# A change to a kernel

A Trainium2 kernel in raw Bass for eight cores. Each change is traced through the code before it is run; then its result is given, and at the end why.

## The inputs

From the reference program:

~~~python
D_MODEL = 1024
BATCH = 8
SEQ = 2048
DEPTH = 1
DEC_BATCH = 16
DEC_SEQ = 2048
HEAD_DIM = 64
N_HEADS_A = 8
N_HEADS_B = 8
WIDTH_A = N_HEADS_A * HEAD_DIM
WIDTH_B = N_HEADS_B * HEAD_DIM
DILATED_PATTERNS = ((128, 1), (512, 4), (2048, 16))
ROPE_THETA = 500000.0
ROPE_DIM = HEAD_DIM // 4
GRID_W = 64
NA_ROWS_MAX = 8
NA_COLS = 16
NA_COL_BLOCK = NA_COLS
NA_COL_SPAN = 2 * NA_COLS
RPB_ROWS = 2 * NA_ROWS_MAX - 1
RPB_COLS = 2 * NA_COLS - 1
D_FF = 2816
CONV_W = 3
EPS = 1e-6
NEG_INF = -1e30
IN_SPLITS = (WIDTH_A, 2 * WIDTH_A, 3 * WIDTH_A, 3 * WIDTH_A + WIDTH_B,
             3 * WIDTH_A + 2 * WIDTH_B, 3 * WIDTH_A + 3 * WIDTH_B, 3 * WIDTH_A + 3 * WIDTH_B + D_MODEL)
IN_COLS = 3 * WIDTH_A + 3 * WIDTH_B + 2 * D_MODEL
def setup_inputs(seed: int = 0) -> dict:
    key = jax.random.key(seed)
    ks = jax.random.split(key, 20)
    D, L = D_MODEL, DEPTH
    def nrm(k, shape, scale):
        return jax.random.normal(k, shape, jnp.float32) * scale
    return {
        "x_prompt": nrm(ks[0], (BATCH, SEQ, D), 1.0),
        "x_sample": nrm(ks[1], (DEC_BATCH, DEC_SEQ, D), 1.0),
        "c_prompt": nrm(ks[2], (BATCH, D), 1.0),
        "c_sample": nrm(ks[3], (DEC_BATCH, D), 1.0),
        "w_ada": nrm(ks[4], (L, D, 6 * D), 0.5 * D ** -0.5),
        "b_ada": nrm(ks[5], (L, 6 * D), 0.02),
        "g_mix_pre": 1.0 + nrm(ks[6], (L, D), 0.05),
        "g_mix_post": 1.0 + nrm(ks[7], (L, D), 0.05),
        "g_ffn_pre": 1.0 + nrm(ks[8], (L, D), 0.05),
        "g_ffn_post": 1.0 + nrm(ks[9], (L, D), 0.05),
        "w_in": nrm(ks[10], (L, D, IN_COLS), D ** -0.5),
        "rpb": nrm(ks[11], (L, N_HEADS_B, RPB_ROWS, RPB_COLS), 0.1),
        "w_branch_a": nrm(ks[12], (L, WIDTH_A, D), WIDTH_A ** -0.5),
        "w_branch_b": nrm(ks[13], (L, WIDTH_B, D), WIDTH_B ** -0.5),
        "w_out": nrm(ks[14], (L, D, D), D ** -0.5),
        "w_up": nrm(ks[15], (L, D, 2 * D_FF), D ** -0.5),
        "conv_w": nrm(ks[16], (L, CONV_W, 2 * D_FF), CONV_W ** -0.5),
        "conv_b": nrm(ks[17], (L, 2 * D_FF), 0.02),
        "w_down": nrm(ks[18], (L, D_FF, D), D_FF ** -0.5),
    }
~~~

## The kernel

This version passes the check below. Parts that the changes do not touch are left out, as marked.

~~~python
import contextlib
import numpy as np
import concourse.bass as bass
import concourse.mybir as mybir
from concourse.bass_utils import run_bass_kernel_spmd
F32 = mybir.dt.float32
BF16 = mybir.dt.bfloat16
AF = mybir.ActivationFunctionType
ALU = mybir.AluOpType
S = 2048
D = 1024
NSEQ = 3
# ... lines 13 to 15 left out
def _rope_tables():
    half = 8
# ... lines 18 to 38 left out
    at, rows, cols, ok, n = {}, [], [], [], 0
# ... lines 40 to 65 left out
        self.at = {}
    def put(self, key, bank, tells=True):
        self.at[key] = (bank, self.count[bank])
# ... lines 69 to 105 left out
    return groups
GROUPS = (b_groups(), a_groups())
# ... lines 108 to 116 stand in the diff
PROJ_BANKS = (6, 7, 2, 3, 4, 5, 0, 1)
MOD_PLACES = {("qk", 0): 4, ("head", 0, 1): 5, ("head", 0, 3): 6, ("head", 0, 5): 7, ("head", 0, 7): 8, ("qk", 1): 9, ("v", 1): 10, ("head", 1, 0): 11, ("head", 1, 2): 12}
QK_ORDER = ([(hp, qk) for hp in range(4) for qk in range(2)], [(hp, qk) for qk in (1, 0) for hp in range(4)])
ROT_Q = 8
def group_index(s, mixer, n):
    return s * 8 * (NG[0] + NG[1]) + mixer * 8 * NG[0] + n
def mod_fills(s, place):
    ch = MOD_PLACES.get(place) if s == 0 else None
    return [] if ch is None else [("modT", ch - 1)] * (ch > 4) + [("mod", ch)] * (ch < 12)
def plan():
    F = Fills()
    for ch in range(4):
# ... lines 129 to 132 left out
    for s in range(NSEQ):
        for mixer in range(2):
# ... lines 135 to 170 left out
        for tcn in range(5):
            for what, c in merge_fills(tcn) if tcn < 4 else ():
                F.put((what, s, tcn, c), n % 8)
                n += 1
                if tcn > 0 and what == "gb":
                    for kind, tt in MERGE_TAIL.get(c, ()):
# ... lines 177 to 182 left out
            for q in range(16):
                F.put(("ln", s + 1, 0, q), 6 + q % 2)
# ... lines 185 to 192 stand in the diff
        return 1
    k = n % 2
# ... lines 195 to 198 left out
def build():
    nc = bass.Bass("TRN2", target_bir_lowering=False)
    def dram(name, shape, kind="ExternalInput", dtype=F32):
        return nc.dram_tensor(name, shape, dtype, kind=kind)
    x_d = dram("x", [NSEQ, S, D])
    y_d = dram("y", [NSEQ, S, D], "ExternalOutput")
    consts_d = dram("consts", [128, NCC])
    sp_d = dram("sp", [128, NSP])
    G_d = dram("G", [8, 128, NTB])
    wada_d = dram("w_ada", [12, 128, 4096])
    wqkv_d = dram("w_qkv", [2, 128, 12288])
    wgate_d = dram("w_gate", [8, 128, 2048])
    wab_d = dram("w_ab", [128, 8192])
    wout_d = dram("w_out", [128, 8192])
    wup_d = dram("w_up", [22, 128, 2048])
    wdn_d = dram("w_down", [128, 22 * D])
# ... lines 215 to 220 stand in the diff
    identb = A("identb", [128, 128], BF16)
    identf = A("identf", [128, 128], F32)
# ... lines 223 to 225 left out
    stat = A("stat", [128, 64], F32)
# ... lines 227 to 230 left out
    def at(name, off, shape, dt):
        return nc.alloc_sbuf_tensor_at(name, shape, dt, offset=ARENA + off)
    hT = at("hT", 0, [128, 8 * S], BF16)
    att = [at("att_b", 32768, [128, 4 * S], BF16), at("att_a", 49152, [128, 4 * S], BF16)]
    qt = [[at("q%d%s" % (hp, "eo"[e]), 65536 + 8192 * hp + 4096 * e, [128, S], BF16) for e in range(2)] for hp in range(4)]
    kt = [at("k%d" % hp, 98304 + 4096 * hp, [128, S], BF16) for hp in range(4)]
    vb = at("v_b", 114688, [128, 4 * 16 * 192], BF16)
    v16 = at("v_far", 114688, [128, 16 * 768], BF16)
    k1 = at("k_near", 192512, [128, S], BF16)
    k4 = [at("k_mid0", 188416, [128, S], BF16), at("k_mid1", 196608, [128, S], BF16)]
    vrow = at("v_rows_b", 139264, [128, 3072], BF16)
    wv = [at("w_v_b", 32768, [128, 4096], BF16), at("w_v_a", 139264, [128, 4096], BF16)]
# ... lines 243 to 250 stand in the diff
    ropt = [at("rot_product%d" % i, 180224 + 4096 * i, [128, S // 2], F32) for i in range(2)]
    csb = at("cos_sin", 188416, [128, 2 * S], BF16)
# ... lines 253 to 257 left out
    wab = at("w_ab", 65536, [128, 8192], BF16)
    GW_AT = (81920, 86016, 98304, 102400, 106496, 114688, 118784, 122880)
# ... lines 260 to 269 stand in the diff
    wup = [at("w_up%d" % i, 32768 + 4096 * i, [128, 2048], BF16) for i in range(3)]
    g2t = at("g2", 180224, [128, D], F32)
# ... lines 272 to 281 left out
    def bank(b, c0=0, n=512, p0=0, np_=128):
        return PS[p0:p0 + np_, b * 512 + c0:b * 512 + c0 + n]
    def bankap(b, off, dims, p0=0, np_=128):
        return bass.AP(PS, p0 * 4096 + b * 512 + off, [[4096, np_]] + [list(x) for x in dims])
    def tap(t, row, off, dims, p0=0, np_=128):
        return bass.AP(t, p0 * row + off, [[row, np_]] + [list(x) for x in dims])
    F = plan()
    st = contextlib.ExitStack()
    sem = lambda name: st.enter_context(nc.semaphore(name))
    s_full = [sem("bank%d_full" % b) for b in range(8)]
    s_free = [sem("bank%d_free" % b) for b in range(8)]
    def full(key):
        return s_full[F[key][0]], F["told", key] + 1
    def freed(key):
        b, g = F[key]
        return s_free[b], g + 1
    COMPUTE = ("pe", "act", "dve")
    s_bar = {e: sem("stage_end_" + e) for e in COMPUTE}
    s_cst, s_cstb, s_eps, s_silu = sem("consts_loaded"), sem("consts_bf16_loaded"), sem("eps_ready"), sem("silu_ready")
    s_ada, s_adal = [sem("w_ada_loaded%d" % i) for i in range(4)], [sem("w_ada_late_loaded%d" % i) for i in range(2)]
    s_col, s_parst = sem("mod_col_ready"), [sem("par_stored%d" % i) for i in range(2)]
    s_ab1, s_g1, s_g2 = sem("a1_b1_loaded"), sem("g1_a2_b2_loaded"), sem("g2_loaded")
    s_x0, s_xn, s_xm = [sem("x_first_loaded%d" % i) for i in range(16)], sem("x_next_loaded"), [sem("x_merge_loaded%d" % i) for i in range(6)]
    s_lsq, s_lrms, s_lrstd, s_lmul, s_hb = sem("ln_squares"), sem("ln_rms"), sem("ln_rstd"), sem("ln_scaled"), sem("h_rows_ready")
    s_tabm, s_tabg, s_tabo, s_tabst, s_tab = sem("limits_loaded"), [sem("bias_loaded%d" % i) for i in range(2)], sem("table_ready"), sem("table_stored"), [sem("table_loaded%d" % i) for i in range(2)]
    s_wv, s_wqk = [sem("w_v_b_loaded"), sem("w_v_a_loaded")], sem("w_qk_loaded")
# ... lines 308 to 316 stand in the diff
    s_x1st, s_xf = [sem("x1_stored%d" % i) for i in range(6)], [sem("x1_loaded%d" % i) for i in range(2)]
    s_upv, s_ctr, s_right = sem("up_ready"), sem("conv_centre"), sem("conv_done")
    s_gelu, s_gT = sem("gelu_ready"), sem("gT_ready")
    s_wup, s_wdn0, s_wdn1 = [sem("w_up_loaded%d" % i) for i in range(3)], sem("w_down_loaded0"), sem("w_down_loaded1")
    s_dn, s_y = sem("down_ready"), [sem("y_stored%d" % i) for i in range(2)]
    def barrier(eng, name, n):
        if name in s_bar:
            eng.drain().then_inc(s_bar[name], 1)
        for e in COMPUTE:
            if e != name:
                eng.wait_ge(s_bar[e], n)
    def wait_x1_stored(eng, s):
        for i in range(6):
            eng.wait_ge(s_x1st[i], 16 * xm_count(s, 12 + i if i < 4 else 6 + i))
    def ln_index(s, which, q):
        return (2 * s + which) * 16 + q
    def x_tile(s, q):
# ... lines 334 to 339 stand in the diff
        return bass.AP(d, (part * NSEQ + s) * D, [[0, 128], [1, D]])
    def pe_mod(pe, ch):
# ... lines 342 to 347 left out
        if g:
            pe.wait_ge(s_free[b], g)
        for sub in range(4):
            for k in range(8):
                i = pe.matmul(bank(b, sub * 3, 3), lhsT=w[:, k * 512 + sub * 128:k * 512 + sub * 128 + 128], rhs=silub[:, k * 3:k * 3 + 3],
                              start=(k == 0), stop=(k == 7), skip_group_check=True)
        i.then_inc(s_full[b], 1)
    def pe_modT(pe, ch):
        b, g = F["modT", ch]
        pe.wait_ge(s_col, ch + 1)
        if g:
            pe.wait_ge(s_free[b], g)
        pe.transpose(out=bank(b, 0, 128, 0, 12), in_=colb[ch % 2][:], identity=identf[:]).then_inc(s_full[b], 1)
    def pe_mod_place(pe, s, place):
        for what, ch in mod_fills(s, place):
# ... lines 363 to 366 left out
    def pe_ln(pe, s, which, q):
# ... lines 368 to 370 left out
        if g:
            pe.wait_ge(s_free[b], g)
# ... lines 373 to 375 left out
    def pe_v(pe, s, mixer):
        pe.wait_ge(s_wv[mixer], 16 * (s + 1))
        for r in range(16):
# ... lines 379 to 381 left out
            if g:
                pe.wait_ge(s_free[b], g)
# ... lines 384 to 388 left out
    def pe_qk(pe, s, mixer):
        pe.wait_ge(s_wqk, 16 * (2 * s + mixer + 1))
        for hp, qk in QK_ORDER[mixer]:
            for tcn in range(4):
                b, g = F["qk", s, mixer, hp, qk, tcn]
                if g:
                    pe.wait_ge(s_free[b], g)
# ... lines 396 to 402 left out
    def pe_rot(pe, s, qk):
        pe.wait_ge(s_ra[qk], (128, 64)[qk] * (s + 1))
        for c in range(4):
            b, g = F["rot", s, qk, c]
            if g:
                pe.wait_ge(s_free[b], g)
            pe.matmul(bank(b), lhsT=swapb[:], rhs=ra[qk][:, c * 512:(c + 1) * 512], start=True, stop=True).then_inc(s_full[b], 1)
    def pe_scores(pe, s, mixer, n):
        h, i = n // NG[mixer], n % NG[mixer]
        hp, e = h // 2, h % 2
        b, g = F["sc", s, mixer, n]
        pe.wait_ge(s_free[b], g)
# ... lines 415 to 421 stand in the diff
            pe.matmul(bank(b, col, nq), lhsT=keys[:, block * 128:(block + 1) * 128], rhs=tap(qt[hp][e], S, *queries), start=True, stop=False, skip_group_check=True)
            add = tap(band, 640, m0, mdims) if mixer else tap(tabs[h % 2], NTB, m0, mdims)
            mm = pe.matmul(bank(b, col, nq), lhsT=identb[:], rhs=add, start=False, stop=True, skip_group_check=True)
            col += nq
        mm.then_inc(s_full[b], 1)
    def pe_weighted(pe, s, mixer, n, touched):
        h, i = n // NG[mixer], n % NG[mixer]
        hp, e = h // 2, h % 2
        pe.wait_ge(*freed(("sc", s, mixer, n)))
        if mixer == 0 and e == 0 and i == 0:
            pe.wait_ge(s_vb[hp], 16 * (s + 1))
        if mixer == 1 and e == 0:
            order, _, block = GROUPS[1][i][0][:3]
            if i == FIRST[1]:
                pe.wait_ge(s_va[hp % 2], 16 * (s * 2 + hp // 2 + 1))
# ... lines 437 to 440 left out
        for order, _, block, queries, nq, mask, pieces in GROUPS[mixer][i]:
            v = (v16, v1[hp % 2], v4[hp % 2])[order] if mixer else vb
            row, v0 = (3072, block * 192) if order else (12288, block * 768 + hp * 192) if mixer else (12288, (hp * 16 + block) * 192)
            for b, p0, np_, (o0, odims) in pieces:
                first = b not in touched
                if first:
                    touched.add(b)
                    pe.wait_ge(s_free[b], F["acc", s, mixer, h, b][1])
# ... lines 449 to 451 left out
        mm.then_inc(s_pv, 1)
    def pe_mixer(pe, s, mixer):
# ... lines 454 to 459 left out
        for hp in range(4):
            for tcn in range(4):
                pe.wait_ge(*freed(("qk", s, mixer, hp, 0, tcn)))
                pe.wait_ge(*freed(("qk", s, mixer, hp, 1, tcn)))
        if mixer == 0:
            pe.wait_ge(s_pad, 10 * s + 9)
        else:
            pe.wait_ge(s_rotk, 64 * (s + 1))
            pe.wait_ge(s_rotq, 128 * (s + 1))
            for r in range(16):
                pe.wait_ge(*freed(("v", s, 1, r)))
# ... lines 471 to 480 left out
    def pe_wo(pe, s, q):
        tcn, tt = q // 4, q % 4
# ... lines 483 to 486 left out
        for hf in range(2):
            b, g = F["wo", s, q, hf]
            pe.wait_ge(s_free[b], g)
            for k in range(8):
                i = pe.matmul(bank(b), lhsT=mg[tcn % 2][:, k * 512 + tt * 128:k * 512 + tt * 128 + 128], rhs=wout[:, k * D + hf * 512:k * D + hf * 512 + 512],
                              start=(k == 0), stop=(k == 7))
            i.then_inc(s_full[b], 1)
    def pe_merge(pe, s):
        pe.wait_ge(s_wab, 16 * (s + 1))
        for tcn in range(4):
            for what, c in merge_fills(tcn):
                b, g = F[what, s, tcn, c]
                pe.wait_ge(s_free[b], g)
# ... lines 500 to 506 stand in the diff
                else:
                    x = int(what == "gb")
                    if tcn == 0:
                        pe.wait_ge(s_gw[c], 16 * (s + 1))
                    for k in range(8):
                        i = pe.matmul(bank(b), lhsT=gw[c][:, x * 1024 + k * 128:x * 1024 + k * 128 + 128],
                                      rhs=hT[:, k * S + tcn * 512:k * S + tcn * 512 + 512], start=(k == 0), stop=(k == 7))
                i.then_inc(s_full[b], 1)
                if what != "gb":
                    continue
                if tcn > 0:
                    for kind, tt in MERGE_TAIL.get(c, ()):
# ... lines 519 to 526 left out
    def pe_ffn(pe, s):
        for j in range(22):
            u = s * 22 + j
            pe.wait_ge(s_wup[u % 3], 16 * ((u - u % 3) // 3 + 1))
            for half in range(2):
                for c in range(2):
                    if u:
                        pe.wait_ge(s_right, 6 * (u - 1) + 3 * half + 2 * c + 1)
# ... lines 535 to 567 left out
        for ch in range(4):
# ... lines 569 to 592 left out
    def act_ln_square(act, s, which, q):
        n = ln_index(s, which, q)
        c = n % 4
        if which == 1:
            for hf in range(2):
                act.wait_ge(*freed(("wo", s, q, hf)))
# ... lines 599 to 604 left out
        act.activation(out=junk[:], in_=xsrc(s, which, q)[:], func=AF.Square, accum_out=stat[:, c:c + 1]).then_inc(s_lsq, 1)
        act.wait_ge(s_lsq, n + 1)
        act.activation(out=stat[:, 4 + c:5 + c], in_=stat[:, c:c + 1], func=AF.Sqrt, scale=1.0 / D, bias=epsb[:, 0:1]).then_inc(s_lrms, 1)
    def ln_key(n):
        return n // 32, n // 16 % 2, n % 16
    def act_ln_write(act, s, which, q):
        b, _ = F["ln", s, which, q]
        act.wait_ge(*full(("ln", s, which, q)))
        act.activation(out=tap(hT, 8 * S, q * 128, [(S, 8), (1, 128)]), in_=tap(PSh, 8192, b * 1024, [(128, 8), (1, 128)]),
                       func=AF.Identity).then_inc(s_free[b], 1)
    def act_q(act, s, mixer):
        for hp in range(4):
            for tcn in range(4):
# ... lines 618 to 620 left out
                for e in range(2):
# ... lines 622 to 624 left out
                    else:
                        i = act.activation(out=qt[hp][e][64 * e:64 * e + 64, tcn * 512:tcn * 512 + 512], in_=bank(b, 0, 512, 64 * e, 64), func=AF.Identity)
                i.then_inc(s_free[b], 1)
    def act_v(act, s):
        act.wait_ge(s_pad, 10 * s + 10)
        for r in range(16):
            b, _ = F["v", s, 1, r]
            act.wait_ge(*full(("v", s, 1, r)))
            act.activation(out=tap(v16, 12288, r * 768, [(192, 4), (128, 2), (1, 64)]), in_=bankap(b, 0, [(128, 4), (64, 2), (1, 64)]),
                           func=AF.Identity).then_inc(s_free[b], 1)
    def act_exp(act, s, mixer, n):
        b, _ = F["sc", s, mixer, n]
        gi = group_index(s, mixer, n)
        act.wait_ge(*full(("sc", s, mixer, n)))
        if gi >= NEXP:
# ... lines 640 to 658 stand in the diff
            act_modT(act, 8)
            act_v(act, s)
            act_modT(act, 9)
        else:
# ... lines 663 to 680 stand in the diff
            act.wait_ge(s_erstd, n - 3)
        act.activation(out=junk[:], in_=src, func=AF.Square, accum_out=stat[:, c:c + 1]).then_inc(s_esq, 1)
        act.wait_ge(s_esq, n + 1)
        act.activation(out=stat[:, 4 + c:5 + c], in_=stat[:, c:c + 1], func=AF.Sqrt, scale=1.0 / D, bias=epsb[:, 0:1]).then_inc(s_erms, 1)
    def act_wo(act, s, q):
        for hf in range(2):
# ... lines 687 to 693 stand in the diff
                if u >= 2:
                    act.wait_ge(s_mg, u - 1)
                for x, what in enumerate(("ga", "gb")):
                    b, _ = F[what, s, tcn, c]
                    act.wait_ge(*full((what, s, tcn, c)))
                    act.activation(out=sig[(c % 2) * 2 + x][:], in_=bank(b), func=AF.Sigmoid).then_inc(s_free[b], 1)
                if tcn > 0:
                    for kind, tt in MERGE_TAIL.get(c, ()):
# ... lines 702 to 719 left out
        ch = isg * 22 + j
        return [spt[:, o + ch:o + ch + 1] for o in (SP_CW0, SP_CW1, SP_CW2, SP_CB)]
    def act_centre(act, u, half, c):
        w0, w1, w2, cb = convs(u % 22, half)
        t = tg if half else tv[u % 2]
        act.wait_ge(s_upv, 4 * u + 2 * half + c + 1)
        act.activation(out=t[:, c * 1024:(c + 1) * 1024], in_=bank(4 * half + 2 * c, 0, 1024), func=AF.Identity, scale=w1, bias=cb).then_inc(s_ctr, 1)
    def act_gelu(act, u):
        for c, (at_, dims) in enumerate(HALVES):
            act.wait_ge(s_right, 6 * u + 5 + c)
            act.activation(out=tap(tg, S, at_, dims), in_=tap(tg, S, at_, dims), func=AF.Gelu_apprx_tanh).then_inc(s_gelu, 1)
# ... lines 731 to 761 left out
        for ch in range(4):
# ... lines 763 to 798 left out
    def dve_ln(dve, s, which, q):
        n = ln_index(s, which, q)
        c = n % 4
        src = xsrc(s, which, q)
# ... lines 803 to 807 left out
        dve.reciprocal(out=stat[:, 8 + c:9 + c], in_=stat[:, 4 + c:5 + c]).then_inc(s_lrstd, 1)
# ... lines 809 to 812 left out
        dve.scalar_tensor_tensor(out=tmp[:], in0=src[:], scalar=stat[:, 8 + c:9 + c], in1=at_[:], op0=ALU.mult, op1=ALU.mult).then_inc(s_lmul, 1)
        dve.wait_ge(s_lmul, n + 1)
        dve.tensor_tensor(out=hb[n % 2][:], in0=tmp[:], in1=bt_[:], op=ALU.add).then_inc(s_hb, 1)
    def dve_table(dve, h):
# ... lines 817 to 822 left out
        dve.scalar_tensor_tensor(out=tabo[:], in0=tabg[h % 2][:], scalar=8.0, in1=tabm[:], op0=ALU.mult, op1=ALU.min).then_inc(s_tabo, 1)
    def dve_v(dve, s, r):
# ... lines 825 to 827 left out
        if r == 0:
            dve.wait_ge(s_pad, 10 * s + 1)
        if m >= 4:
            dve.wait_ge(s_vst[r % 4], 16 * (m // 4))
        dve.tensor_copy(out=tap(vrow, 3072, r % 4 * 768, [(192, 4), (128, 2), (1, 64)]),
                        in_=bankap(b, 0, [(128, 4), (64, 2), (1, 64)])).then_inc(s_free[b], 1)
    def dve_k(dve, s, mixer):
        for hp in range(4):
            for tcn in range(4):
# ... lines 837 to 843 left out
                i.then_inc(s_free[b], 1)
                if s == 0 and mixer == 0 and tcn == 3:
                    dve_table(dve, 4 + hp)
    def dve_rope(dve, s, qk):
# ... lines 848 to 850 left out
        for c in range(4):
            m = (s * 2 + 1 - qk) * 4 + c
            lo, hi, p0 = c * 512, (c + 1) * 512, c % 2 * 512
# ... lines 854 to 856 left out
            dve.tensor_tensor(out=ropt[0][:, p0:p0 + 512], in0=ra[qk][:, lo:hi], in1=csb[:, lo:hi], op=ALU.mult).then_inc(s_rp1, 1)
            dve.wait_ge(*full(("rot", s, qk, c)))
            dve.tensor_tensor(out=ropt[1][:, p0:p0 + 512], in0=bank(b), in1=csb[:, S + lo:S + hi], op=ALU.mult).then_inc(s_free[b], 1)
            dve.wait_ge(s_rp1, m + 1)
# ... lines 861 to 884 stand in the diff
                dve_v(dve, s, r)
                if s == 0 and r % 4 == 3:
# ... lines 887 to 896 left out
            if s == 0:
                dve_mod(dve, 10)
# ... lines 899 to 911 stand in the diff
        dve.reciprocal(out=stat[:, 8 + c:9 + c], in_=stat[:, 4 + c:5 + c]).then_inc(s_erstd, 1)
        dve.wait_ge(s_erstd, n + 1)
        dve.scalar_tensor_tensor(out=src, in0=src, scalar=stat[:, 8 + c:9 + c], in1=gt[:], op0=ALU.mult, op1=ALU.mult).then_inc(s_en, 1)
        dve.wait_ge(s_en, n + 1)
    def dve_gated(dve, s, tcn, c):
        dve.wait_ge(*freed(("a", s, tcn, c)))
        dve.wait_ge(*freed(("b", s, tcn, c)))
        o = (c % 2) * 2
        dve.tensor_tensor(out=mg[tcn % 2][:, c * 512:(c + 1) * 512], in0=sig[o][:], in1=sig[o + 1][:], op=ALU.add).then_inc(s_mg, 1)
    def dve_merge(dve, s):
        for tcn in range(4):
# ... lines 923 to 928 stand in the diff
                    dve_gate(dve, s, tcn, c, 1)
# ... lines 930 to 936 left out
    def dve_gate(dve, s, tcn, c, x):
        y, g = (("a", "ga"), ("b", "gb"))[x]
        b, _ = F[y, s, tcn, c]
        t = sig[(c % 2) * 2 + x]
        dve.wait_ge(*full((y, s, tcn, c)))
        dve.wait_ge(*freed((g, s, tcn, c)))
        dve.tensor_tensor(out=t[:], in0=bank(b), in1=t[:], op=ALU.mult).then_inc(s_free[b], 1)
    def dve_merge_tail(dve, s, tcn, c):
        for kind, tt in MERGE_TAIL.get(c, ()):
            if kind == "wo":
# ... lines 947 to 952 left out
                for hf in range(2):
                    x1 = xm[q % 6][:, hf * 512:hf * 512 + 512]
                    dve.tensor_tensor(out=x1, in0=bank(b + hf), in1=x1, op=ALU.add).then_inc(s_free[b + hf], 1)
# ... lines 956 to 961 left out
    def dve_taps(dve, u, half):
# ... lines 963 to 967 left out
        dve.wait_ge(s_ctr, 4 * u + 2 * half + 2)
# ... lines 969 to 972 left out
        dve.wait_ge(s_right, 6 * u + 3 * half + 1)
# ... lines 974 to 977 left out
    def dve_ffn(dve, s):
# ... lines 979 to 982 left out
        for q in range(16):
# ... lines 984 to 991 left out
            dve.tensor_tensor(out=xf[q % 2][:], in0=bank(2 * (q % 3), 0, 1024), in1=xf[q % 2][:], op=ALU.add).then_inc(s_y1, 1)
# ... lines 993 to 997 left out
        for ch in range(4):
# ... lines 999 to 1009 left out
    def pool_times(pool, u):
        j = u % 22
        for c, (at_, dims) in enumerate(HALVES):
# ... lines 1013 to 1018 stand in the diff
            pool.wait_ge(s_hb, 16)
        pool.memset(tap(vrow, 3072, 64, [(192, 16), (1, 64)]), 1.0).then_inc(s_pad, 1)
        for hp in range(4):
            for e in range(2):
                pool.wait_ge(s_pad, 10 * s + 1 + 2 * hp + e)
                pool.memset(qt[hp][e][64 - 64 * e:128 - 64 * e, :], 0.0).then_inc(s_pad, 1)
        if s == 0:
            for ch in range(4, 12):
                if ch == 5:
# ... lines 1028 to 1064 stand in the diff
            if 1 <= j < 20:
                pool.wait_ge(s_upv, 4 * u)
# ... lines 1067 to 1080 left out
    def pool_program(pool):
        for t, c0, n in ((identb, C_ID, 128), (band, C_BAND, 640), (swapb, C_SW, 128)):
            pool.dma_start(out=t[:], in_=consts_d.ap()[:, c0:c0 + n]).then_inc(s_cstb, 16)
        for ch in range(4):
# ... lines 1085 to 1089 left out
        for s in range(NSEQ):
            pool_mixers(pool, s)
            pool_attention_a(pool, s)
            pool.wait_ge(s_pv, group_index(s, 1, 8 * NG[1]))
            for c in (5, 6, 7):
                pool.dma_start(out=gw[c][:], in_=wgate_d.ap()[c]).then_inc(s_gw[c], 16)
# ... lines 1096 to 1104 left out
    def sp_start(sp):
        for dst, src in ((identf, consts_d.ap()[:, C_ID:C_ID + 128]), (spt, sp_d.ap())):
            sp.dma_start(out=dst[:], in_=src).then_inc(s_cst, 16)
# ... lines 1108 to 1111 left out
        sp.dma_start(out=tabm[:], in_=consts_d.ap()[:, C_M:C_M + NTB]).then_inc(s_tabm, 16)
        sp.dma_start(out=tabg[0][:], in_=G_d.ap()[0]).then_inc(s_tabg[0], 16)
        sp.wait_ge(s_hb, 16)
        sp.dma_start(out=tabg[1][:], in_=G_d.ap()[1]).then_inc(s_tabg[1], 16)
    def sp_table_out(sp, h):
        sp.wait_ge(s_tabo, h + 1)
        sp.dma_start(out=tab_d.ap()[h], in_=tabo[:]).then_inc(s_tabst, 16)
        if h < 6:
            sp.dma_start(out=tabg[h % 2][:], in_=G_d.ap()[h + 2]).then_inc(s_tabg[h % 2], 16)
    def sp_v_row(sp, s, mixer, r):
        sp.wait_ge(*freed(("v", s, mixer, r)))
# ... lines 1123 to 1128 left out
    def sp_values_b(sp, s):
# ... lines 1130 to 1137 left out
        for hp in range(4):
            sp.dma_start(out=tap(vb, 12288, hp * 3072, [(192, 16), (1, 192)]),
                         in_=bass.AP(v_d, hp * 192, [[768, 128], [128 * 768, 16], [1, 192]])).then_inc(s_vb[hp], 16)
# ... lines 1141 to 1158 stand in the diff
                    sp.wait_ge(*freed(("qk", s, 1, hp, qk, tcn)))
                for rows, src in rotated(hp, qk):
                    sp.dma_start(out=ra[qk][rows], in_=src).then_inc(s_ra[qk], 16)
        for r in range(16):
            sp_v_row(sp, s, 1, r)
            if r in (5, 12):
                qk = int(r == 5)
                sp.wait_ge(s_rp, (s * 2 + 2 - qk) * 4)
                for hp in range(4):
                    for rows, src in rotated(hp, qk):
                        sp.dma_start(out=src, in_=ra[qk][rows]).then_inc(s_rotk if qk else s_rotq, 16)
            if r in (5, 9, 13, 15):
                sp_v_mid(sp, s, 0, r // 4 - (r < 15))
    def rotated(hp, qk):
        if qk:
            return [(slice(hp * 32, hp * 32 + 32), kt[hp][48:80, :])]
        return [(slice(hp * 32 + 16 * e, hp * 32 + 16 * e + 16), qt[hp][e][48 + 16 * e:64 + 16 * e, :]) for e in range(2)]
    def sp_v_mid(sp, s, hp, c):
        if hp == 0:
            sp.wait_ge(s_vsa[c], 64 * (s + 1))
        sp.dma_start(out=tap(v4[hp % 2], 3072, c * 768, [(192, 4), (1, 192)]),
# ... lines 1180 to 1194 stand in the diff
            sp.dma_start(out=t[:], in_=rows_of(par_d, part, s)).then_inc(s_g1, 16)
        for q in range(6):
            sp.dma_start(out=xm[q][:], in_=x_tile(s, q)).then_inc(s_xm[q], 16)
        for q in range(16):
            for hf in range(2):
                sp.wait_ge(*freed(("wo", s, q, hf)))
# ... lines 1201 to 1227 left out
        sp.dma_start(out=y_tile(s, q), in_=xf[q % 2][:]).then_inc(s_y[q % 2], 16)
# ... lines 1229 to 1311 left out
~~~

## The check

Each version is built for the chip and then run in the instruction-level simulator with its race detector on. The run must end, and the outputs must be finite and agree with the reference within bounds. A version can fail by a data race, a semaphore race, a deadlock, NaN or inf, wrong values, a read of memory that it has not written, or a refusal by the build. The simulator fills memory that was never written with NaN and refuses most reads of bytes that still belong to an earlier tile.

## Change 1, to the kernel above

~~~diff
--- before.py
+++ after.py
@@ -108,9 +108,9 @@
 NG = (len(GROUPS[0]), len(GROUPS[1]))
 DONE = [[max(i for i, g in enumerate(groups) if any(piece[0] == b for unit in g for piece in unit[6])) + 1 for b in range(4)] for groups in GROUPS]
 FIRST = [min(i for i, g in enumerate(GROUPS[1]) if g[0][0] == order) for order in range(3)]
-RDEN_AT = ((4, 5, 6, 7), (1, 3, 5, 7))
 LOOK = 3
 NEXP = 6
+ATT_BETWEEN = {7: (1, 2), 8: (3, 4), 9: (5, 6), 10: (7,)}
 DN0 = 16
 NEXT_LN = [(q,) for q in range(10)] + [(10, 11)] + [(q + 1,) for q in range(11, 15)] + [()]
 HALVES = ((0, ((1536, 2), (1, 512))), (512, ((1, 1024),)))
@@ -185,8 +185,8 @@
     return F
 MERGE_TAIL = {1: (("wo", 0),), 2: (("wo", 1),), 3: (("wo", 2),), 4: (("wo", 3), ("ln", 0)), 5: (("ln", 1),), 6: (("ln", 2),), 7: (("ln", 3),)}
 def merge_fills(tcn):
-    start = [("b", 0), ("ga", 0), ("gb", 0), ("b", 1), ("ga", 1), ("gb", 1), ("a", 0), ("a", 1)] if tcn == 0 else []
-    return start + [(what, c) for c in range(2 if start else 0, 8) for what in ("a", "b", "ga", "gb")]
+    start = [("b", 0), ("ga", 0), ("gb", 0), ("b", 1), ("ga", 1), ("gb", 1), ("ga", 2), ("gb", 2), ("a", 0), ("a", 1), ("a", 2), ("b", 2)] if tcn == 0 else []
+    return start + [(what, c) for c in range(3 if start else 0, 8) for what in ("a", "b", "ga", "gb")]
 def merge_tail_fill(F, kind, s, tcn, tt, n):
     if kind == "ln":
         F.put(("ln", s, 1, tcn * 4 + tt), n % 8)
@@ -215,6 +215,7 @@
     x1_d = dram("x1", [16, 128, D], "Internal")
     par_d = dram("par", [6, NSEQ, D], "Internal")
     tab_d = dram("tab", [8, 128, NTB], "Internal", BF16)
+    rden_d = dram("rden_rows", [2, S], "Internal")
     cs_d = dram("cos_sin_rows", [128, 2 * S], "Internal", BF16)
     v_d = dram("v_rows", [2, S, 768], "Internal", BF16)
     A = nc.alloc_sbuf_tensor
@@ -243,8 +244,8 @@
     wqk = at("w_qk", 147456, [128, 8192], BF16)
     v1 = [at("v_near%d" % i, 139264 + 6144 * i, [128, 16 * 192], BF16) for i in range(2)]
     v4 = [at("v_mid%d" % i, 151552 + 6144 * i, [128, 16 * 192], BF16) for i in range(2)]
-    num = [at("num%d" % i, 163840 + 8192 * i, [128, S], F32) for i in range(2)]
-    den = [at("den", 180224, [128, S], F32), at("den_b", 57344, [128, S], F32)]
+    sums = [at("sums%d" % i, off, [128, S], F32) for i, off in enumerate((163840, 172032, 57344))]
+    rdenb = at("rden", 180224, [128, S], F32)
     tabs = [at("table%d" % i, 188416 + 6144 * i, [128, NTB], BF16) for i in range(2)]
     expb = [at("exp%d" % i, 200704 + 1024 * i, [128, 512], BF16) for i in range(NEXP)]
     ra = [at("rot%d" % i, 163840 + 8192 * i, [128, S], BF16) for i in range(2)]
@@ -260,10 +261,10 @@
     gw = [at("w_gate%d" % c, GW_AT[c], [128, 2048], BF16) for c in range(8)]
     wout = at("w_out", 139264, [128, 8192], BF16)
     mg = [at("merged0", 90112, [128, 4096], BF16), at("merged1", 155648, [128, 4096], BF16)]
-    XM_AT = (188416, 192512, 196608, 126976, 131072, 135168)
+    XM_AT = (176128, 180224, 196608, 126976, 131072, 135168)
     xm = [at("x_merge%d" % i, XM_AT[i], [128, D], F32) for i in range(6)]
     g1t, a2t, b2t = [at(n, 163840 + 4096 * i, [128, D], F32) for i, n in enumerate(("g1", "a2", "b2"))]
-    sig = [at("sig%d" % i, 176128 + 2048 * i, [128, 512], F32) for i in range(4)]
+    sig = [at("sig%d" % i, 188416 + 2048 * i, [128, 512], F32) for i in range(4)]
     lnt = [at("ln2_tmp0", 184320, [128, D], F32), at("ln2_tmp1", 110592, [128, D], F32)]
     hb = [at("h_rows%d" % i, 200704 + 2048 * i, [128, D], BF16) for i in range(2)]
     junk = at("squares", 204800, [128, D], BF16)
@@ -308,9 +309,10 @@
     s_pad = sem("zeros_and_ones")
     s_csd, s_cs, s_ra, s_rp1, s_rp, s_rotk, s_rotq = sem("cos_sin_rounded"), sem("cos_sin_loaded"), [sem("rot_loaded%d" % i) for i in range(2)], sem("rope_products"), sem("rope_rows"), sem("rope_k_stored"), sem("rope_q_stored")
     s_vst, s_vsa = [sem("v_row_stored%d" % i) for i in range(4)], [sem("v_rows_a_stored%d" % i) for i in range(4)]
-    s_vb, s_va, s_kc = [sem("v_b_loaded%d" % i) for i in range(4)], [sem("v_near_loaded%d" % i) for i in range(2)], sem("k_reordered")
+    s_vb, s_va, s_kc = [sem("v_b_loaded%d" % i) for i in range(4)], [sem("v_near_loaded%d" % i) for i in range(2)], [sem("k_mid_reordered"), sem("k_near_reordered")]
     s_vm = [[sem("v_mid%d_loaded%d" % (c, i)) for c in range(4)] for i in range(2)]
-    s_pv, s_ln, s_rden, s_att = sem("pv_done"), sem("log_den"), sem("rden_ready"), sem("att_written")
+    s_pv, s_att, s_attl = sem("pv_done"), sem("att_written"), sem("att_last_written")
+    s_drow, s_rrow, s_rst, s_rden = sem("den_row_gathered"), sem("den_row_inverted"), sem("rden_row_stored"), [sem("rden_spread%d" % e) for e in range(2)]
     s_wab, s_gw, s_wo = sem("w_ab_loaded"), [sem("w_gate_loaded%d" % c) for c in range(8)], sem("w_out_loaded")
     s_sig, s_mul, s_mg = sem("sigmoid_ready"), sem("gated"), sem("merged_ready")
     s_esq, s_erms, s_erstd, s_en, s_y1 = sem("res_squares"), sem("res_rms"), sem("res_rstd"), sem("res_normed"), sem("y_ready")
@@ -334,6 +336,14 @@
         return bass.AP(x_d, (s * S + RES[q]) * D, [[16 * D, 128], [1, D]])
     def y_tile(s, q):
         return bass.AP(y_d, (s * S + RES[q]) * D, [[16 * D, 128], [1, D]])
+    def att_done(s, mixer):
+        return s * 15 + (15 if mixer else 8)
+    def head_index(s, mixer, h):
+        return (s * 2 + mixer) * 8 + h
+    def sums_of(s, mixer, h):
+        return sums[h % 3 if s and mixer == 0 else h % 2]
+    def den_row(h):
+        return stat[:, 32 + 16 * (h % 2):48 + 16 * (h % 2)]
     def xsrc(s, which, q):
         return xm[q % 6] if which else x0[q] if s == 0 else xn
     def rows_of(d, part, s):
@@ -415,7 +425,7 @@
         if mixer == 0 and i == 0:
             pe.wait_ge(s_tab[h % 2], 16 * (s * 4 + h // 2 + 1))
         if mixer == 1 and e == 0 and i in FIRST[1:]:
-            pe.wait_ge(s_kc, (s * 4 + hp) * 2 + 3 - FIRST.index(i))
+            pe.wait_ge(s_kc[FIRST.index(i) == 1], s * 4 + hp + 1)
         col = 0
         for order, block, _, queries, nq, (m0, mdims), pieces in GROUPS[mixer][i]:
             keys = (kt[hp], k1, k4[hp % 2])[order]
@@ -500,7 +510,9 @@
                 if what in ("a", "b"):
                     x = int(what == "b")
                     if tcn == c == 0:
-                        pe.wait_ge(s_att, (s * 2 + 2 - x) * 4)
+                        pe.wait_ge(s_att, att_done(s, 1 - x))
+                        if x == 0:
+                            pe.wait_ge(s_attl, s + 1)
                     for k in range(4):
                         i = pe.matmul(bank(b), lhsT=wab[:, x * 4096 + k * D + c * 128:x * 4096 + k * D + c * 128 + 128],
                                       rhs=att[1 - x][:, k * S + tcn * 512:k * S + tcn * 512 + 512], start=(k == 0), stop=(k == 3))
@@ -640,19 +652,6 @@
             act.wait_ge(s_pv, gi - NEXP + 1)
         col = sum(u[4] for u in GROUPS[mixer][n % NG[mixer]])
         act.activation(out=expb[gi % NEXP][:, 0:col], in_=bank(b, 0, col), func=AF.Exp, scale=0.125).then_inc(s_free[b], 1)
-    def den_slot(s, mixer, hp):
-        return hp % 2 if s and mixer == 0 else 0
-    def act_rden(act, s, mixer, hp, k):
-        p = (s * 2 + mixer) * 4 + hp
-        half = den[den_slot(s, mixer, hp)][:, k % 2 * 1024:k % 2 * 1024 + 1024]
-        if k < 2:
-            for e in range(2):
-                for b in (2 * k, 2 * k + 1) if mixer else range(4):
-                    act.wait_ge(*freed(("acc", s, mixer, 2 * hp + e, b)))
-            act.activation(out=half, in_=half, func=AF.Ln).then_inc(s_ln, 1)
-        else:
-            act.wait_ge(s_ln, 2 * p + k - 1)
-            act.activation(out=half, in_=half, func=AF.Exp, scale=-1.0).then_inc(s_rden, 1)
     def act_mixer(act, s, mixer):
         if mixer == 1 and s == 0:
             act_q(act, s, 1)
@@ -663,18 +662,13 @@
             act_q(act, s, mixer)
             if mixer:
                 act_v(act, s)
-        extra = {(2 * hp + 2) * NG[mixer] + RDEN_AT[mixer][k]: (hp, k) for hp in range(3) for k in range(4)}
         for n in range(8 * NG[mixer]):
             act_exp(act, s, mixer, n)
-            if n in extra:
-                act_rden(act, s, mixer, *extra[n])
             j = n - LOOK
             if s == 0 and j >= 0 and j % NG[mixer] == 0 and ("head", mixer, j // NG[mixer] - 1) in MOD_PLACES:
                 act_modT(act, MOD_PLACES["head", mixer, j // NG[mixer] - 1] - 1)
         if s == 0 and ("head", mixer, 7) in MOD_PLACES:
             act_modT(act, MOD_PLACES["head", mixer, 7] - 1)
-        for k in range(4):
-            act_rden(act, s, mixer, 3, k)
     def act_epilogue(act, n, src):
         c = 16 + n % 4
         if n >= 4:
@@ -687,7 +681,6 @@
             act.wait_ge(*full(("wo", s, q, hf)))
         act_epilogue(act, s * 32 + q, bank(F["wo", s, q, 0][0], 0, 1024))
     def act_merge(act, s):
-        act.wait_ge(s_att, (s * 2 + 2) * 4)
         for tcn in range(4):
             for c in range(8):
                 u = (s * 4 + tcn) * 8 + c
@@ -861,24 +854,29 @@
             dve.wait_ge(*freed(("rot", s, qk, c)))
             dve.tensor_tensor(out=ra[qk][:, lo:hi], in0=ropt[0][:, p0:p0 + 512], in1=ropt[1][:, p0:p0 + 512], op=ALU.add).then_inc(s_rp, 1)
     def dve_copy(dve, s, mixer, h, b):
+        dve.wait_ge(s_pv, group_index(s, mixer, h * NG[mixer] + DONE[mixer][b]))
+        if b == 0 and h >= (3 if s and mixer == 0 else 2):
+            dve.wait_ge(s_att, s * 15 + (8 + h - 1 if mixer else h - 2 if s else h - 1))
+        out, in_ = sums_of(s, mixer, h)[:, b * 512:(b + 1) * 512], bank(b)
+        if mixer == 0:
+            out, in_ = tap(sums_of(s, mixer, h), S, b * 512, [(32, 4), (128, 4), (1, 32)]), bankap(b, 0, [(128, 4), (32, 4), (1, 32)])
+        dve.tensor_copy(out=out, in_=in_).then_inc(s_free[b], 1)
+    def dve_invert(dve, s, mixer, h):
+        n = head_index(s, mixer, h)
+        dve.wait_ge(s_drow, 16 * (n + 1))
+        dve.reciprocal(out=den_row(h), in_=den_row(h)).then_inc(s_rrow, 1)
+    def normalised(eng, s, mixer, h):
         hp, e = h // 2, h % 2
-        p = (s * 2 + mixer) * 4 + hp
-        dve.wait_ge(s_pv, group_index(s, mixer, h * NG[mixer] + DONE[mixer][b]))
-        one = s == 0 or mixer == 1
-        if p >= 2 - one:
-            dve.wait_ge(s_att, p - 1 + one)
-        d, n_ = den[den_slot(s, mixer, hp)], num[hp % 2]
-        for t, p0 in ((d, 64 - 64 * e), (n_, 64 * e)):
-            if mixer == 0:
-                out, in_ = tap(t, S, b, [(128, 4), (512, 4), (4, 32)], 64 * e, 64), bankap(b, 0, [(128, 4), (32, 4), (1, 32)], p0, 64)
-            else:
-                out, in_ = t[64 * e:64 * e + 64, b * 512:(b + 1) * 512], bank(b, 0, 512, p0, 64)
-            i = dve.tensor_copy(out=out, in_=in_)
-        i.then_inc(s_free[b], 1)
-    def dve_att(dve, s, mixer, hp):
-        p = (s * 2 + mixer) * 4 + hp
-        dve.wait_ge(s_rden, 2 * (p + 1))
-        dve.tensor_tensor(out=att[mixer][:, hp * S:(hp + 1) * S], in0=num[hp % 2][:], in1=den[den_slot(s, mixer, hp)][:], op=ALU.mult).then_inc(s_att, 1)
+        src = sums_of(s, mixer, h)
+        if mixer == 0:
+            return eng.tensor_tensor(out=tap(att[0], 4 * S, hp * S, [(1, 4), (512, 4), (4, 128)], 64 * e, 64),
+                                     in0=src[64 * e:64 * e + 64, :].rearrange("p (a b c) -> p a b c", a=4, b=4),
+                                     in1=rdenb[64 * e:64 * e + 64, :].rearrange("p (a b c) -> p a b c", a=4, b=4), op=ALU.mult)
+        return eng.tensor_tensor(out=att[1][64 * e:64 * e + 64, hp * S:(hp + 1) * S], in0=src[64 * e:64 * e + 64, :],
+                                 in1=rdenb[64 * e:64 * e + 64, :], op=ALU.mult)
+    def dve_att_last(dve, s):
+        dve.wait_ge(s_rden[1], 16 * (head_index(s, 1, 7) // 2 + 1))
+        normalised(dve, s, 1, 7).then_inc(s_attl, 1)
     def dve_mixer(dve, s, mixer):
         if mixer == 0:
             for r in range(16):
@@ -899,13 +897,11 @@
         for h in range(8):
             if h > 0 and ("mod", MOD_PLACES.get(("head", mixer, h - 1))) in mod_fills(s, ("head", mixer, h - 1)):
                 dve_mod(dve, MOD_PLACES["head", mixer, h - 1])
-            if h and h % 2 == 0:
-                dve_att(dve, s, mixer, h // 2 - 1)
             for b in range(4):
                 dve_copy(dve, s, mixer, h, b)
+            dve_invert(dve, s, mixer, h)
         if s == 0 and ("head", mixer, 7) in MOD_PLACES:
             dve_mod(dve, MOD_PLACES["head", mixer, 7])
-        dve_att(dve, s, mixer, 3)
     def dve_normed(dve, n, src, gt):
         c = 16 + n % 4
         dve.wait_ge(s_erms, n + 1)
@@ -923,6 +919,7 @@
             if tcn == 0:
                 for c in range(2):
                     dve_gate(dve, s, tcn, c, 1)
+                dve_att_last(dve, s)
             for c in range(8):
                 dve_gate(dve, s, tcn, c, 0)
                 if tcn > 0 or c > 1:
@@ -1013,6 +1010,15 @@
             pool.wait_ge(s_gelu, 2 * u + c + 1)
             pool.wait_ge(s_right, 6 * u + c + 2)
             pool.tensor_tensor(out=tap(gT, 22 * S, j * S + at_, dims), in0=tap(tg, S, at_, dims), in1=tap(tv[u % 2], S, at_, dims), op=ALU.mult).then_inc(s_gT, 1)
+    def pool_att(pool, s, mixer, h):
+        pool.wait_ge(s_rden[h % 2], 16 * (head_index(s, mixer, h) // 2 + 1))
+        pool.wait_ge(s_pad, 10 * s + 9 + mixer)
+        if s or mixer or h:
+            pool.wait_ge(s_att, s * 15 + mixer * 8 + h)
+        if mixer:
+            pool.wait_ge(s_kc[0], s * 4 + (2, 3, 3, 4, 4, 4, 4)[h])
+            pool.wait_ge(s_kc[1], s * 4 + (2, 2, 3, 3, 4, 4, 4)[h])
+        normalised(pool, s, mixer, h).then_inc(s_att, 1)
     def pool_mixers(pool, s):
         pool.dma_start(out=wqk[:], in_=wqkv_d.ap()[0][:, 4096:12288]).then_inc(s_wqk, 16)
         if s == 0:
@@ -1028,37 +1034,62 @@
                     pool.wait_ge(s_tabst, 128)
                 else:
                     pool.wait_ge(*full(("mod", 3 if ch == 4 else ch - 2)))
+                if ch == 11:
+                    pool_ones_far(pool, s)
                 pool.dma_start(out=wada_late[ch % 2][:], in_=wada_d.ap()[ch]).then_inc(s_adal[ch % 2], 16)
+                for h in ATT_BETWEEN.get(ch, ()):
+                    pool_att(pool, s, 0, h)
                 if ch == 4:
                     pool.dma_start(out=cs_d.ap(), in_=consts_d.ap()[:, C_COS:C_COS + 2 * S]).then_inc(s_csd, 16)
                 if ch == 6:
                     pool_weights_a(pool, s)
+                    pool_att(pool, s, 0, 0)
         else:
             pool_weights_a(pool, s)
+            for h in range(8):
+                pool_att(pool, s, 0, h)
     def pool_weights_a(pool, s):
         pool.wait_ge(*full(("qk", s, 0, 3, 1, 3)))
         pool.dma_start(out=wqk[:], in_=wqkv_d.ap()[1][:, 4096:12288]).then_inc(s_wqk, 16)
         for i in range(4):
             pool.wait_ge(s_vst[i], 16 * (4 * s + 4))
         pool.dma_start(out=wv[1][:], in_=wqkv_d.ap()[1][:, 0:4096]).then_inc(s_wv[1], 16)
-    def pool_attention_a(pool, s):
+    def pool_ones_far(pool, s):
         pool.wait_ge(s_pv, group_index(s, 0, 8 * NG[0]))
         pool.wait_ge(s_pad, 10 * s + 9)
+        pool.wait_ge(s_att, att_done(s, 0))
         pool.memset(tap(v16, 12288, 64, [(192, 64), (1, 64)]), 1.0).then_inc(s_pad, 1)
+    def pool_attention_a(pool, s):
+        if s:
+            pool_ones_far(pool, s)
         pool.wait_ge(s_rotk, 64 * (s + 1))
         pool.wait_ge(s_rp, 8 * (s + 1))
-        for hp in range(4):
-            if hp >= 2:
-                pool.wait_ge(s_pv, group_index(s, 1, (2 * hp - 2) * NG[1]))
-            pool.tensor_copy(out=k4[hp % 2][:], in_=tap(kt[hp], S, 0, [(512, 4), (1, 128), (128, 4)])).then_inc(s_kc, 1)
+        pool_k_mid(pool, s, 0)
+        pool_k_near(pool, s, 0)
+        pool_k_mid(pool, s, 1)
+        for hp in range(1, 4):
+            pool_k_near(pool, s, hp)
             if hp == 3:
+                pool.wait_ge(s_pv, group_index(s, 1, 6 * NG[1]))
+                for c in range(5):
+                    pool.dma_start(out=gw[c][:], in_=wgate_d.ap()[c]).then_inc(s_gw[c], 16)
+            pool_att(pool, s, 1, 2 * hp - 2)
+            if hp < 3:
+                pool_k_mid(pool, s, hp + 1)
+            if hp == 2:
                 pool.dma_start(out=wab[:], in_=wab_d.ap()).then_inc(s_wab, 16)
-            if hp >= 1:
-                pool.wait_ge(s_pv, group_index(s, 1, (2 * hp - 1) * NG[1] + FIRST[1] + 8))
-            pool.tensor_copy(out=k1[:], in_=tap(kt[hp], S, 0, [(1, 128), (128, 4), (512, 4)])).then_inc(s_kc, 1)
-        pool.wait_ge(s_pv, group_index(s, 1, 6 * NG[1]))
-        for c in range(5):
-            pool.dma_start(out=gw[c][:], in_=wgate_d.ap()[c]).then_inc(s_gw[c], 16)
+            pool_att(pool, s, 1, 2 * hp - 1)
+        pool_att(pool, s, 1, 6)
+    def pool_k_mid(pool, s, hp):
+        if hp >= 2:
+            pool.wait_ge(s_pv, group_index(s, 1, (2 * hp - 2) * NG[1]))
+            pool.wait_ge(s_att, s * 15 + 8 + 2 * hp - 3)
+        pool.tensor_copy(out=k4[hp % 2][:], in_=tap(kt[hp], S, 0, [(512, 4), (1, 128), (128, 4)])).then_inc(s_kc[0], 1)
+    def pool_k_near(pool, s, hp):
+        if hp >= 1:
+            pool.wait_ge(s_pv, group_index(s, 1, (2 * hp - 1) * NG[1] + FIRST[1] + 8))
+            pool.wait_ge(s_att, s * 15 + 8 + 2 * hp - 2)
+        pool.tensor_copy(out=k1[:], in_=tap(kt[hp], S, 0, [(1, 128), (128, 4), (512, 4)])).then_inc(s_kc[1], 1)
     def pool_ffn(pool, s):
         for j in range(22):
             u = s * 22 + j
@@ -1141,18 +1172,35 @@
         if s == 0:
             for h in range(4, 8):
                 sp_table_out(sp, h)
+    def sp_table(sp, s, h):
+        if h >= 2:
+            sp.wait_ge(s_pv, group_index(s, 0, (h - 1) * NG[0]))
+        sp.dma_start(out=tabs[h % 2][:], in_=tab_d.ap()[h]).then_inc(s_tab[h % 2], 16)
     def sp_tables(sp, s):
         if s == 0:
             sp.wait_ge(s_tabst, 128)
+        for h in range(2):
+            sp_table(sp, s, h)
         for h in range(8):
-            if h >= 2:
-                sp.wait_ge(s_pv, group_index(s, 0, (h - 1) * NG[0]))
-            sp.dma_start(out=tabs[h % 2][:], in_=tab_d.ap()[h]).then_inc(s_tab[h % 2], 16)
+            if h + 2 < 8:
+                sp_table(sp, s, h + 2)
+            sp_den(sp, s, 0, h)
+    def sp_den(sp, s, mixer, h):
+        n, e = head_index(s, mixer, h), h % 2
+        for b in range(4):
+            sp.wait_ge(*freed(("acc", s, mixer, h, b)))
+        sp.dma_start(out=den_row(h), in_=tap(sums_of(s, mixer, h), S, 0, [(16, 128), (1, 16)], 64 - 64 * e, 1)).then_inc(s_drow, 16)
+        if h >= 2:
+            sp.wait_ge(s_att, s * 15 + (8 if mixer else 0) + h - 1)
+        sp.wait_ge(s_rrow, n + 1)
+        sp.dma_start(out=bass.AP(rden_d, e * S, [[16, 128], [1, 16]]), in_=den_row(h)).then_inc(s_rst, 16)
+        sp.wait_ge(s_rst, 16 * (n + 1))
+        sp.dma_start(out=rdenb[64 * e:64 * e + 64, :], in_=bass.AP(rden_d, e * S, [[0, 64], [1, S]])).then_inc(s_rden[e], 16)
     def sp_rope(sp, s):
         sp.wait_ge(s_pv, group_index(s, 0, 8 * NG[0]))
         sp.wait_ge(s_csd, 16)
         sp.dma_start(out=csb[:], in_=cs_d.ap()).then_inc(s_cs, 16)
-        sp.wait_ge(s_att, (s * 2 + 1) * 4)
+        sp.wait_ge(s_att, att_done(s, 0))
         for qk in (1, 0):
             for hp in range(4):
                 for tcn in range(4):
@@ -1180,15 +1228,22 @@
                      in_=bass.AP(v_d, (S + c) * 768 + hp * 192, [[4 * 768, 128], [512 * 768, 4], [1, 192]])).then_inc(s_vm[hp % 2][c], 16)
     def sp_values_a(sp, s):
         sp.wait_ge(*full(("v", s, 1, 15)))
-        for hp in range(4):
-            if hp >= 2:
-                sp.wait_ge(s_pv, group_index(s, 1, (2 * hp - 2) * NG[1]))
-            for c in range(4) if hp else ():
-                sp_v_mid(sp, s, hp, c)
-            sp.dma_start(out=tap(v1[hp % 2], 3072, 0, [(192, 16), (1, 192)]),
-                         in_=bass.AP(v_d, S * 768 + hp * 192, [[768, 128], [128 * 768, 16], [1, 192]])).then_inc(s_va[hp % 2], 16)
+        for hp in range(2):
+            sp_values_of(sp, s, hp)
+        for h in range(8):
+            if h in (1, 3):
+                sp_values_of(sp, s, (h + 3) // 2)
+            sp_den(sp, s, 1, h)
+    def sp_values_of(sp, s, hp):
+        if hp >= 2:
+            sp.wait_ge(s_pv, group_index(s, 1, (2 * hp - 2) * NG[1]))
+        for c in range(4) if hp else ():
+            sp_v_mid(sp, s, hp, c)
+        sp.dma_start(out=tap(v1[hp % 2], 3072, 0, [(192, 16), (1, 192)]),
+                     in_=bass.AP(v_d, S * 768 + hp * 192, [[768, 128], [128 * 768, 16], [1, 192]])).then_inc(s_va[hp % 2], 16)
     def sp_merge(sp, s):
-        sp.wait_ge(s_att, (s * 2 + 2) * 4)
+        sp.wait_ge(s_att, att_done(s, 1))
+        sp.wait_ge(s_attl, s + 1)
         for i in range(2):
             sp.wait_ge(s_parst[i], 48 * 6)
         for t, part in ((g1t, 2), (b2t, 3), (a2t, 4)):
~~~

### Trace

1. Hunks in order.
- Constants: `RDEN_AT` goes, `ATT_BETWEEN` comes.
- `merge_fills(0)` puts c=2 into the opening.
- New DRAM `rden_d`.
- `num`/`den` become `sums` (163840, 172032, 57344) and `rdenb` (180224).
- `xm[0..2]` and `sig` move.
- `s_kc` is split; `s_attl`, `s_drow`, `s_rrow`, `s_rst` and two `s_rden` are added.
- Helpers `att_done`, `head_index`, `sums_of`, `den_row`.
- PE waits on `s_kc`, `s_att`, `s_attl`.
- ACT loses its Ln/Exp inversion and the `s_att` wait in `act_merge`.
- DVE copies whole banks and inverts a gathered row.
- Pool multiplies 15 heads per sequence, DVE the last.
- Pool and SP orders are rewritten around this.

2. Layout in mixer 0. Formerly bank column 128i+32j+k went to b+128i+512j+4k. Now the copy uses `tap(..., b * 512, [(32, 4), (128, 4), (1, 32)])`, so it goes to 512b+128j+32i+k. Viewed as (a b c) that is a=b, b=j, c=32i+k. The output `[(1, 4), (512, 4), (4, 128)]` sends it to b+512j+4(32i+k) = b+512j+128i+4k. The two agree.

3. Denominator row. The old code took it from partitions 64-64e; `sp_den` reads one partition at 64-64e. Gather: `den_row[p, c]` = sums[16p+c]. The store writes e·S+16p+c, and the spread broadcasts 2048 floats to partitions 64e..64e+63, the numerator's partitions. `stat` columns 32..63 are used; the printed uses reach 16+3+8=27. The source has shape 1×128×16 against 128×16, 2048 elements each. Is the leading 1 refused? No printed rule says so, and the Trainium skill's DMA page describes splitting by the slowest non-size-1 dim. A small doubt remains.

4. Operands of the product. Pool reads `sums` and `rdenb`, both F32 in SBUF, and writes bf16 in SBUF with three free dims. No PSUM is touched. For the DVE product both inputs start at partition 64. `dve_copy` has one PSUM input and writes F32 to SBUF.

5. Reuse of `sums`. For s=0, h=2 waits `s_att`≥1 (head 0 read); h=7 waits 6 (head 5 read). For s=1 mixer 0, h=3 waits 15+1, head 0, with three slots. For mixer 1, h=4 waits s·15+8+3, which covers head 2. The gather of the old row precedes `s_rden`, hence precedes that product. Mixer 1's h=0 comes after `sp_rope` waited `att_done(s, 0)` and after the rotated rows were stored, since PE waits `s_rotk` and `s_rotq`.

6. Reuse of `rdenb`, `rden_d` and `den_row`. `sp_den` h=2 waits `s_att`≥1 before the store and spread; h=7 waits 6, head 5. Head 7 of mixer 1 counts in `s_attl`, and `sp_merge` waits it before sequence s+1. `den_row` is gathered again only after `s_rst` reached 16(n+1) for every earlier n. `s_rden[e]`: n=14 and n=15 ask 16·8, the eighth on each parity. One spread per parity is outstanding, because the next is behind the product that waited for it.

7. Counts. `s_att` gains 8+7 per sequence: `att_done` gives 15s+8 and 15s+15. `pool_att(s, 1, h)` waits 15s+8+h, its own predecessors. `s_kc`: Pool issues mid0, near0, mid1, near1, att0, mid2, att1, near2, att2, mid3, att3, near3, att4, att5, att6. Tuple `(2, 3, 3, 4, 4, 4, 4)` matches mids before each, `(2, 2, 3, 3, 4, 4, 4)` the nears. PE's order 1 selects `s_kc[1]`, near; order 2 selects mid.

8. Can s=0 mixer 0 lock up? Pool's ch=7 waits `full(("mod", 5))`, placed after head 1, then does atts 1 and 2. Copies of heads 2, 3, 4 need atts 0, 1, 2; att 0 stands after ch=6, which waits mod 4 in the qk stage. ch=8 waits mod 6 (after head 3) and gives atts 3, 4 for copies 5, 6. ch=9 waits mod 7 (after head 5) and gives att 5 for copy 7. ch=10 waits mod 8 (after head 7), then att 7. Each product stands behind a head PE can finish without it. On SP, table 7 is behind den 4, which needs att 2. `dve_invert(h)` needs only the gather, which SP issues before its `s_att` wait. No cycle closes.

9. Moving `pool_ones_far` to ch=11: it follows `full(("mod", 9))`, in PE's mixer-1 qk place, and att 7 at ch=10. `act_v` waits the pad; PE reaches mod 9 before the v fills. The order is open.

10. Mixer 1. SP h=1 waits pv of heads 0 and 1 in `sp_values_of(2)`, then den 1; head 1 needs only copy 0. `pool_k_near(2)` waits pv inside head 3, needing copy 2, hence att 0, already issued. `pool_k_near(3)` waits inside head 5, needing copy 4, hence att 2, issued. The gate loads wait head 5; copy 5 needs att 3, done earlier. Copy 7 needs att 5, after head 5. The chain advances.

11. DMA overwrites. `wab` (65536..81920, q0 and q1) follows the wait for four heads. Gates 0..4 cover q2 and kt0..kt2 after six heads; Pool's own kt reads are ordered through `s_kc` and `s_pv`.

12. Merge opening. Twelve fills, eight banks: ga2 and gb2 fill the seventh and eighth, a0 returns to b0's bank, a1 to ga0's, a2 to gb0's, b2 to b1's. Those are freed by the DVE gate of b0, ACT, ACT, and the gate of b1, all before `dve_att_last` or independent of it. ACT's c=2 waits `s_mg`≥1, which needs a0; a0 does not need ga2 freed. ga3 waits for ga2's bank, freed after that. No cycle.

13. Moved `sig`, 188416..196608, covers k_mid0 and k_near. With the `s_att` wait gone, does ACT overwrite keys? It waits `full` of ga, a matmul after all scores. The Trainium skill's TensorE page states matmuls start and complete in program order, so the key reads are over. `xm[0]`, `xm[1]` lie over sums1 and `rdenb`; `xm[2]` over k_mid1. SP waits `att_done(s, 1)` and `s_attl` first.

14. `g2t` at 180224 now lies under `xm[1]` instead of `sig`. Its load wait is in lines left out; a stage barrier and `wait_x1_stored` exist but their callers are not printed. Similarly `wada_late` is unprinted. Mod 11 precedes head 1's weighted products in PE order, and `pool_k_near(1)` waits for those before att (1,0), so an overlap with att_a is ordered.

15. Forecast: the counts, layouts and progress chains close. The riskiest new access is Pool's product reading `rdenb` while SP refills it; `sp.wait_ge(s_att, ... + h - 1)` closes it. The residue is the hidden `g2` wait and the gather's shape. A pass is expected, with a data race next.

Verdict before the run: it passes the check (chance of passing: 79 in 100).

### Result

The version passed the check. It also gave the right result on a Trainium2 chip.

## Why change 1 passed

A near version failed with a data race:

~~~text
RaceCondition: Serialization hazard (Pool instruction with Q7 core 4 reading SBUF partitions 64-79 then Pool instruction with Q7 core 0 reading SBUF partitions 64-79): the earlier instruction is Pool instruction #48 and engine Pool is only synchronized with Pool instructions through #45 when the current instruction issues; two Q7 cores both reading, or both writing, the same 16 SBUF partitions at the same time can corrupt data and hang the Pool engine (seen on trn2 hardware). Make the Pool engine wait for the earlier instruction's completion before it issues the current one.
Earlier instruction:
[cut]
~~~

From that version to this one:

~~~diff
--- before.py
+++ after.py
@@ -1013,4 +1013,10 @@
     def pool_att(pool, s, mixer, h):
         pool.wait_ge(s_rden[h % 2], 16 * (head_index(s, mixer, h) // 2 + 1))
+        pool.wait_ge(s_pad, 10 * s + 9 + mixer)
+        if s or mixer or h:
+            pool.wait_ge(s_att, s * 15 + mixer * 8 + h)
+        if mixer:
+            pool.wait_ge(s_kc[0], s * 4 + (2, 3, 3, 4, 4, 4, 4)[h])
+            pool.wait_ge(s_kc[1], s * 4 + (2, 2, 3, 3, 4, 4, 4)[h])
         normalised(pool, s, mixer, h).then_inc(s_att, 1)
     def pool_mixers(pool, s):
@@ -1052,4 +1058,5 @@
         pool.wait_ge(s_pv, group_index(s, 0, 8 * NG[0]))
         pool.wait_ge(s_pad, 10 * s + 9)
+        pool.wait_ge(s_att, att_done(s, 0))
         pool.memset(tap(v16, 12288, 64, [(192, 64), (1, 64)]), 1.0).then_inc(s_pad, 1)
     def pool_attention_a(pool, s):
@@ -1077,8 +1084,10 @@
         if hp >= 2:
             pool.wait_ge(s_pv, group_index(s, 1, (2 * hp - 2) * NG[1]))
+            pool.wait_ge(s_att, s * 15 + 8 + 2 * hp - 3)
         pool.tensor_copy(out=k4[hp % 2][:], in_=tap(kt[hp], S, 0, [(512, 4), (1, 128), (128, 4)])).then_inc(s_kc[0], 1)
     def pool_k_near(pool, s, hp):
         if hp >= 1:
             pool.wait_ge(s_pv, group_index(s, 1, (2 * hp - 1) * NG[1] + FIRST[1] + 8))
+            pool.wait_ge(s_att, s * 15 + 8 + 2 * hp - 2)
         pool.tensor_copy(out=k1[:], in_=tap(kt[hp], S, 0, [(1, 128), (128, 4), (512, 4)])).then_inc(s_kc[1], 1)
     def pool_ffn(pool, s):
~~~

The risk is on Pool's own queue. `normalised` makes each odd-head product start at partition 64 (`64 * e`), and cores are counted from the operand's start partition, as the message's own pairs show, so core 0 takes partitions 64-79. The `kt` copies in `pool_k_mid` and `pool_k_near` start at 0, where core 4 takes 64-79. The message states the deciding rule: two Q7 cores reading, or writing, the same 16 partitions at once can corrupt data and hang Pool. The GPSIMD page of the Trainium skill adds that consecutive Pool instructions are no barrier between cores.

The near version's message names core 4 reading 64-79, then core 0 reading them. That fits a key copy followed by an odd-head product in mixer 1, likely the mid copy of hp 2 before head 1; the pair is not named.

Here `pool_att` waits `s_kc[0]` for 4s+3 and `s_kc[1]` for 4s+2 at that head: exactly the mid and near copies issued by then. In the other direction, `pool_k_mid` waits 15s+8+2hp-3 and `pool_k_near` 15s+8+2hp-2, the products already issued. The `s_pad` waits cover the memsets, `s_att` the earlier products, and the wait for `att_done(s, 0)` before the memset of the far ones covers mixer 0's products. All these waits are what separates the near version from this one.

The trace in hindsight. Step 1 says that `xm[0..2]` move, but `XM_AT` changes only its first two entries: `xm[2]` stays at 196608. The outcome was reached without the risk that the near version met. Step 7 recounted the `s_att` and `s_kc` waits in `pool_att` correctly (tuples against mid0, near0, mid1, near1, att0, mid2, att1 and on) but treated them as counters, not as the ordering of Pool against itself. Step 4 checked operand memory and not which core serves partition 64. Step 15 named the `rdenb` refill as riskiest; that access is indeed closed by the `s_att` wait in `sp_den`.

Steps 9 and 14 rested partly on left-out lines. The pass settles for this check the gather's shape in step 3 and the `g2` load in step 14.

To carry over. When elementwise work moves to Pool with operands starting at partition 64 beside Pool instructions starting at 0, map the Q7 cores from each start partition and check that Pool waits for the earlier instruction's completion in both directions.
